# A change to a kernel

A Trainium2 kernel in Tile. Each change is traced through the code before it is run; then its result is given, and at the end why.

## The inputs

From the reference program:

~~~python
D_MODEL = 1024
BATCH = 1
SEQ = 2048
DEPTH = 1
CHUNK = 64
N_MIXERS = 4
N_HEADS = 16
HEAD_DIM = D_MODEL // N_HEADS
SB_BLOCK = 128
GMLP_BLOCK = 128
GMLP_WIDTH = 2 * D_MODEL
GMLP_GROUPS = 8
CONV_WIDTH = 3
BAND_CHUNKS = 8
REL_CLIP = 128
D_FF = -(-8 * D_MODEL // (3 * 256)) * 256
EPS = 1e-6
kernel_name = "hybrid_chunk_causal_trunk"
_drawn_inputs = setup_inputs
def setup_inputs(seed: int = 0) -> dict:
    key = jax.random.key(seed)
    ks = jax.random.split(key, 21)
    na, nb, ncv, nd = (_n_layers_of(m) for m in range(N_MIXERS))
    D = D_MODEL
    nrm = lambda k, shape: jax.random.normal(k, shape, jnp.float32)
    return {
        "x": nrm(ks[0], (BATCH, SEQ, D)),
        "c": nrm(ks[1], (BATCH, D)),
        "ada_w": _dense(ks[2], (DEPTH, D, 6 * D), D, 0.5),
        "ada_b": 0.02 * nrm(ks[3], (DEPTH, 6 * D)),
        "norm_g": 1.0 + 0.1 * nrm(ks[4], (DEPTH, 4, D)),
        "ffn_w_in": _dense(ks[5], (DEPTH, D, 2 * D_FF), D),
        "ffn_w_out": _dense(ks[6], (DEPTH, D_FF, D), D_FF),
        "sb_w_qkv": _dense(ks[7], (na, D, 3 * D), D),
        "sb_w_o": _dense(ks[8], (na, D, D), D),
        "sg_w_in": _dense(ks[9], (nb, D, 2 * GMLP_WIDTH), D),
        "sg_ln_g": 1.0 + 0.1 * nrm(ks[10], (nb, GMLP_WIDTH)),
        "sg_w_s": _dense(ks[11], (nb, GMLP_GROUPS, GMLP_BLOCK, GMLP_BLOCK), GMLP_BLOCK),
        "sg_bias": 1.0 + 0.1 * nrm(ks[12], (nb, GMLP_GROUPS, GMLP_BLOCK)),
        "sg_w_out": _dense(ks[13], (nb, GMLP_WIDTH, D), GMLP_WIDTH),
        "sc_w_in": _dense(ks[14], (ncv, D, 3 * D), D),
        "sc_conv_w": _dense(ks[15], (ncv, CONV_WIDTH, D), CONV_WIDTH),
        "sc_w_out": _dense(ks[16], (ncv, D, D), D),
        "cb_w_qkv": _dense(ks[17], (nd, D, 3 * D), D),
        "cb_rel_bias": 0.5 * nrm(ks[18], (nd, N_HEADS, 2 * REL_CLIP + 1)),
        "cb_w_o": _dense(ks[19], (nd, D, D), D),
    }
def setup_inputs(seed=0):
    import zlib
    import numpy as np
    out = dict(_drawn_inputs(seed))
    spreads = {}
    factors = {}
    for name, (base, spread) in spreads.items():
        noise = np.random.default_rng([zlib.crc32(name.encode()), seed]).standard_normal(out[name].shape)
        drawn = base * np.exp(spread * noise) if base else spread * noise
        out[name] = __import__('jax').numpy.asarray(drawn.astype(out[name].dtype))
    for name, factor in factors.items():
        out[name] = (out[name] * factor).astype(out[name].dtype)
    return out
~~~

## The kernel

This version passes the check below. Parts that the changes do not touch are left out, as marked.

~~~python
from contextlib import ExitStack
from itertools import count
import concourse.bass as bass
import concourse.tile as tile
from concourse import mybir
from concourse.masks import make_identity
from concourse._compat import with_exitstack
F32 = mybir.dt.float32
F32R = mybir.dt.float32r
AF = mybir.ActivationFunctionType
ALU = mybir.AluOpType
PSUM = bass.MemoryType.PSUM
DRAM = bass.MemoryType.DRAM
P = 128
D = 1024
S = 2048
KC = D // P
NH = 16
HD = 64
NPAIR = NH // 2
BT = 512
NB = S // BT
FF = 2816
FC = FF // P
EPS = 1e-6
QK_SCALE = HD ** -0.5
PARKED = (1, 0)
STEPS = [(p, b) for p in range(NPAIR) for b in range(NB)]
STEPS.insert(1, STEPS.pop(STEPS.index(PARKED)))
EARLY = STEPS[:2]
VGAP = 2
BY_COLUMNS = 1
def value_halves(p, b):
    if p == NPAIR - 1 or (p, b) == PARKED:
        return []
    if p == 0 or (p, b) == (2, PARKED[1]):
        return [0, 1]
    return [p % 2 ^ 1]
def value_group(p):
    return (p + 1) // 2
def slices_of(p, b):
    return 2 * KC + KC * len(value_halves(p, b)) + VGAP
SLICES = [0, 0] + [slices_of(p, b) for p, b in STEPS[2:]]
# ... lines 44 to 46 left out
def needs():
    weight = 0.0
    for p in range(NPAIR):
        for b in range(NB):
            at = STEPS.index((p, b)) if (p, b) != PARKED else STEPS.index((p, 1)) - 1
            yield weight, sum(SLICES[: at + 1]) + 1 + MARGIN
            weight += 8 * (b + DIAG_WEIGHT)
def pace_points():
    hull = [(0.0, AHEAD)]
    for point in list(needs())[2:]:
        while len(hull) > 1:
# ... lines 58 to 60 left out
            hull.pop()
        hull.append(point)
    return hull
PACE = pace_points()
def pace(weight):
    for (w0, n0), (w1, n1) in zip(PACE, PACE[1:]):
        if weight <= w1:
            break
# ... lines 69 to 75 stand in the diff
    [("av", 9), ("score", 0), ("proj", 0), ("turn", 6), ("turn", 5),
     ("sig", 0), ("stick", 0), ("high", 6), ("low", 6)],
    [("av", 9), ("score", 0), ("proj", 0), ("high", 6), ("low", 6), ("sig", 0), ("stick", 0)],
]
# ... lines 80 to 86 stand in the diff
    (2, 1, 4): [("square", 2, 0)],
    (2, 1, 5): [("square", 2, 1)],
    (2, 1, 6): [("square", 2, 2)],
    (2, 1, 7): [("square", 2, 3), ("scale", 2, 0), ("scale", 2, 1)],
    (2, 0, 0): [("scale", 2, 2), ("load", 3)],
# ... lines 92 to 99 left out
}
NORM_AT = {
    None: [], 1: [],
    2: [(0, 6), (2, 2), (3, 2), (3, 4), (3, 6)],
# ... lines 104 to 113 stand in the diff
        for tag, gap in PLACES:
            if gap:
                pool = ctx.enter_context(tc.tile_pool(name=f"gap_{tag}", bufs=1))
                self.of[f"gap_{tag}"] = pool
                tc.nc.vector.memset(pool.tile([P, gap // 4], F32, name=f"gap_{tag}"), 0.0)
            self.of[tag] = ctx.enter_context(tc.tile_pool(name=f"at_{tag}", bufs=1))
        self.rest = ctx.enter_context(tc.tile_pool(name="rest", bufs=1))
    def tile(self, shape, dtype, name, tag, bufs):
        return self.of.get(tag, self.rest).tile(shape, dtype, name=name, tag=tag, bufs=bufs)
@with_exitstack
def hybrid_trunk_kernel(
# ... lines 125 to 137 left out
    wv: bass.AP,
# ... lines 139 to 142 left out
):
    nc = tc.nc
    const = ctx.enter_context(tc.tile_pool(name="const", bufs=1))
    dram = ctx.enter_context(tc.tile_pool(name="dram", bufs=1, space=DRAM))
# ... lines 147 to 163 left out
    gate_rows = dram.tile([2, P, D], F32, name="gate_rows")
    q_park = dram.tile([P, 2, BT], F32, name="q_park")
    k_park = dram.tile([P, 2, BT], F32, name="k_park")
    v_s = {
        (p, b): dram.tile([P, 4, 2, 2, HD], F32, name=f"v_s{p}_{b}")
        for p in range(NPAIR) for b in range(NB) if (p, b) != EARLY[0]
    }
    h_s = [dram.tile([P, KC, 2, BT], F32, name=f"h_s{b}") for b in range(NB)]
    o_s = [dram.tile([2, NPAIR, P, BT], F32, name=f"o_s{b}") for b in range(NB)]
    wo_s = [dram.tile([P, KC, 2, BT], F32, name=f"wo_s{half}") for half in range(2)]
    x1_s = dram.tile([S, D], F32, name="x1_s")
    h2_s = [dram.tile([P, KC, BT], F32, name=f"h2_s{b}") for b in range(NB)]
    h2_t = [dram.tile([P, 4, KC // 2, BT], F32, name=f"h2_t{s}") for s in range(NB // 2)]
    act_s = {
        (product, s): dram.tile([P, 4, FC // 2, P], F32, name=f"act_s{product}_{s}")
        for product in range(1, 8) for s in range(NB // 2)
# ... lines 180 to 182 left out
        nc.scalar.activation(junk, src, AF.Square, accum_out=ssq)
# ... lines 184 to 189 left out
        nc.tensor.matmul(acc, lhs[0], rhs[0], start=first, stop=False, **kw)
        nc.tensor.matmul(acc, lhs[0], rhs[1], start=False, stop=False, **kw)
        nc.tensor.matmul(acc, lhs[1], rhs[0], start=False, stop=last, **kw)
    att = Places(ctx, tc)
    zps = ctx.enter_context(tc.tile_pool(name="zps", bufs=3, space=PSUM))
# ... lines 195 to 201 left out
    weights, keys, values, queries = {}, {}, {}, {}
# ... lines 203 to 209 left out
        hl = att.tile([P, 2, KC, P], F32R, name=f"w{p}_{t}", tag="wkq", bufs=BUFS["wkq"])
# ... lines 211 to 213 left out
    def load_value_weights(g, half, tag="wraw"):
# ... lines 215 to 218 left out
        hl = att.tile([P, 2, KC // 2, 2 * P], F32R, name=f"wv{g}_{half}", tag="wv", bufs=BUFS["wv"])
# ... lines 220 to 224 left out
        hl = value_weights(g, half)
# ... lines 226 to 253 left out
    def ada_done(seg, ps, which, ks=slice(0, KC)):
# ... lines 255 to 265 left out
    def late_modulation(segs, tag, n, ahead, waits, pool, ptag, acc_tag="tmp", rows_tag="wraw", settle=3, pace=1, inside=None):
        chunks = [(seg, half, k0) for seg in segs for half in range(2) for k0 in range(0, KC, n)]
        loaded = []
        def load():
            if len(loaded) < len(chunks):
                loaded.append(ada_load(*chunks[len(loaded)], n, tag, BUFS[tag]))
        for _ in range(ahead):
            load()
        for at, (seg, half, k0) in enumerate(chunks):
            if ahead == 0 or at == 0:
                if ahead == 0:
                    load()
                for _ in range(waits):
                    yield
            if k0 == 0:
                acc = att.tile([P, BT], F32, name=f"aacc{seg}_{half}", tag=acc_tag, bufs=BUFS[acc_tag])
            for i in range(n):
                ada_add(acc, loaded[at], k0, i, k0 + i == 0)
                for _ in range(pace):
                    yield
            if ahead:
                load()
            if k0 + n < KC:
                continue
# ... lines 290 to 293 left out
            for _ in range(settle):
                yield
            while inside and slice_at[0] not in inside:
                yield
            ps = pool.tile([P, BT], F32, name=f"ap{seg}_{half}", tag=ptag)
            if seg in (2, 5):
                nc.tensor.matmul(ps, ones, acc, start=True, stop=True)
                nc.vector.tensor_tensor(rows[:, 0], ps, rows[:, 0], op=ALU.add)
# ... lines 302 to 307 left out
            yield
    x_tiles, x_norm, x_rstd, x_cols, x_row = {}, {}, {}, {}, {}
    x_places = {}
    def x_load(b, *which, tag="v"):
        for i in which or range(4):
            r0 = b * BT + i * P
            if b == 3 and i > 1:
                if i == 2:
                    x_places[b] = att.tile([P, 2, D], F32, name=f"x{b}_{i}", tag="qt", bufs=BUFS["qt"])
                tok = x_places[b][:, i % 2]
            else:
                tok = att.tile([P, D], F32, name=f"x{b}_{i}", tag=tag, bufs=BUFS[tag])
            nc.sync.dma_start(tok, x[r0 : r0 + P])
            x_tiles[b, i] = tok
    def cols_load(b, *which):
        for m in which or range(KC // 2):
            cols = att.tile([P, 2, BT], F32, name=f"xc{b}_{m}", tag="kt", bufs=BUFS["kt"])
            nc.sync.dma_start(cols, xt[b // 2, :, 2 * m : 2 * m + 2])
            x_cols[b, 2 * m], x_cols[b, 2 * m + 1] = cols[:, 0], cols[:, 1]
    def x_square(b, i):
        junk = x_tiles[b, i]
        if b == 0:
# ... lines 330 to 336 stand in the diff
        tok = x_tiles.pop((b, i))
        if b > 0:
            x_norm[b, i] = tok
        nc.vector.tensor_scalar(x_norm[b, i], tok, x_rstd.pop((b, i)), None, op0=ALU.mult)
    def x_spread(b, i):
        nc.vector.tensor_scalar(x_tiles[b, i][:, :P], ones, x_rstd.pop((b, i)), None, op0=ALU.mult)
    def x_share(b):
        pool, tag = (tps, "t") if b < 2 else (accps, "acc")
        pt = pool.tile([P, BT], F32, name=f"xr{b}", tag=tag)
        for i in range(4):
            tok = x_tiles.pop((b, i))
            nc.tensor.transpose(pt[:, i * P : (i + 1) * P], tok[:, :P], ident)
        x_row[b] = pt
        if b > 1:
            x_row[b] = att.tile([P, BT], F32, name=f"xv{b}", tag="tmp", bufs=BUFS["tmp"])
            nc.scalar.copy(x_row[b], pt)
    x_do = {
        "load": lambda b: x_load(b, tag="wraw"), "cols": cols_load, "square": x_square, "scale": x_scale,
# ... lines 355 to 374 left out
    def modulate(hl, b, k):
        gain, add = g_eff[:, 0, k : k + 1], mod[:, 0, k : k + 1]
        if b not in BY_FEATURES:
            u = att.tile([P, BT], F32, name=f"hf{b}_{k}", tag="tmp", bufs=BUFS["tmp"])
            nc.scalar.activation(u, x_turn(b, k), AF.Identity, bias=add, scale=gain)
            nc.vector.tensor_copy(hl[:, 0], u)
            nc.vector.tensor_tensor(hl[:, 1], u, f32(hl[:, 0]), op=ALU.subtract)
            return
        u = x_cols.pop((b, k))
        if k % 2 == 0 or b == 1:
            nc.scalar.activation(hl[:, 0], u, AF.Identity, bias=add)
            nc.vector.scalar_tensor_tensor(
                hl[:, 1], u, add, f32(hl[:, 0]), op0=ALU.add, op1=ALU.subtract
            )
        else:
            nc.scalar.activation(u, u, AF.Identity, bias=add, scale=gain)
# ... lines 391 to 403 stand in the diff
            return
        if k % 2 == 0:
            ht = att.tile([P, 2, 2, BT], F32R, name=f"ht0_{b}_{k // 2}", tag="ht", bufs=BUFS["ht"])
            norm_h.setdefault(b, []).extend([ht[:, 0], ht[:, 1]])
            norm_tile[b] = ht
        for ahead in range(0 if k == 0 else k + 2, min(k + 3, KC)):
            scale_cols(b, ahead)
        modulate(norm_h[b][k], b, k)
        if k % 2 == 1:
            out_of = h_s[b][:, k - 1 : k + 1], f32(norm_tile[b])
            if b == 1 and k < 4:
# ... lines 415 to 421 stand in the diff
        for e in range(2):
            for part in range(2):
                nc.sync.dma_start(
                    f32(kt[part * HD : (part + 1) * HD, e]), k_park[e * HD : (e + 1) * HD, part]
                )
        qt = att.tile([P, 2, 2, BT], F32R, name=f"qt{p}_{b}", tag="qt", bufs=BUFS["qt"])
        for e in range(2):
            for half in range(2):
                nc.sync.dma_start(
                    f32(qt[half * HD : (half + 1) * HD, e]), q_park[e * HD : (e + 1) * HD]
                )
        v = att.tile([P, 4, 2, 2, HD], F32R, name=f"v{p}_{b}", tag="v", bufs=BUFS["v"])
        nc.sync.dma_start(f32(v), v_s[p, b])
        keys[p, b], queries[p, b], values[p, b] = kt, qt, v
    def project(at):
        p, b = STEPS[at]
        begun = at < 2
        parked = (p, b) == PARKED
# ... lines 440 to 446 stand in the diff
                    first_norm(1, 2 + (t == 0))
                return first_acc[p, t]
            acc = accps.tile([P, BT], F32, name=f"pj{p}_{b}_{t}", tag="acc")
            for k in range(KC):
                if t == 1 and p == 0:
                    first_norm(b, NORM_IN_KEYS[b].get(k, KC))
                for what, *which in X_AT.get((at, t, k), []):
                    x_do[what](*which)
# ... lines 455 to 460 stand in the diff
                else:
                    value_product(acc, value_group(p), h, t - 2, k)
                slice_at[0] = k
                yield
            return acc
        halves_of_v = value_halves(p, b)
        def ready_weights(t, k):
            first_v = t > 1 and t - 2 == halves_of_v[0]
            if b == NB - 1 and p + 1 < NPAIR:
# ... lines 470 to 475 left out
                if first_v and k == 1:
                    split_weights(p + 1, 0)
                if t == 3 and k == 4 and p + 2 < NPAIR:
                    load_value_weights(p // 2 + 1, 0)
            if STEPS[at - 1] == (p - 1, NB - 1) and p % 2 == 1 and p + 1 < NPAIR:
# ... lines 481 to 485 left out
                    split_value_weights(value_group(p), 1)
        def split(acc, tag):
            place = "wraw" if parked else "qkn"
            hl = att.tile([P, 2, BT], F32R, name=f"{tag}n{p}_{b}", tag=place, bufs=BUFS[place])
# ... lines 490 to 502 stand in the diff
            kt = att.tile([P, 2, BT], F32R, name=f"kt{p}_{b}", tag="kt", bufs=BUFS["kt"])
            for e in range(2):
                for part in range(2):
                    nc.sync.dma_start(
                        f32(kt[part * HD : (part + 1) * HD, e]), f32(n[e * HD : (e + 1) * HD, part])
# ... lines 508 to 515 stand in the diff
                nc.sync.dma_start(*out_of)
        else:
            qt = att.tile([P, 2, 2, BT], F32R, name=f"qt{p}_{b}", tag="qt", bufs=BUFS["qt"])
            for e in range(2):
                for half in range(2):
                    nc.sync.dma_start(
                        f32(qt[half * HD : (half + 1) * HD, e]), f32(n[e * HD : (e + 1) * HD])
# ... lines 523 to 534 stand in the diff
            for pair in range(2):
                nc.sync.dma_start(
                    v_s[2 * value_group(p) + pair, b][:, 2 * half : 2 * half + 2], f32(vn[:, :, pair])
# ... lines 538 to 560 stand in the diff
        for qb in range(NB)
        for e in range(2)
        for sc in range(qb, -1, -1)
    ]
    def projections():
        for at in range(len(STEPS)):
            yield from project(at)
# ... lines 568 to 577 left out
    def score(i, r):
        p, e, qb, sc = units[i]
# ... lines 580 to 589 left out
    def sigmoids(i, r):
        z = scores.pop((i, r))
        p, e, qb, sc = units[i]
# ... lines 593 to 603 left out
    def break_sticks(i, r):
        p, e, qb, sc = units[i]
        left, rest, a, n = sticks.pop((i, r))
        rev = slice(n - 1, None, -1)
        if sc == qb:
            nc.vector.tensor_tensor_scan(
                rest[:, rev], left[:, rev], begin[:, BT - n : BT][:, rev],
                initial=0.0, op0=ALU.mult, op1=ALU.add,
# ... lines 612 to 623 left out
    def turn(i, j):
        p, e, qb, sc = units[i]
# ... lines 626 to 636 left out
        hl = att.tile([P, 2, BT], F32R, name=f"aT{i}_{j}", tag="aT", bufs=BUFS["aT"])
# ... lines 638 to 640 left out
        hl, t0 = halves[i, j]
# ... lines 642 to 647 left out
        hl, t0 = halves.pop((i, j))
        if sc == qb and j == 0:
            accs[p, e, qb] = accps.tile([P, BT], F32, name=f"o{p}_{e}_{qb}", tag="acc")
        acc = accs[p, e, qb]
# ... lines 652 to 658 left out
            o = att.tile([P, BT], F32, name=f"os{p}_{e}_{qb}", tag="tmp", bufs=BUFS["tmp"])
# ... lines 660 to 666 left out
    def row_load(m):
# ... lines 668 to 676 left out
        for seg in range(2):
            src = ada_cols_first[seg] if m == BY_COLUMNS else ada_rows[m - (m > BY_COLUMNS), seg]
# ... lines 679 to 701 left out
    K_HALVES = [slice(0, KC // 2), slice(KC // 2, KC)]
    def weights_load(half, *which):
        ks = K_HALVES[half]
        for of in which:
# ... lines 706 to 713 left out
    def weights_high(half, *which):
        ks = K_HALVES[half]
        for of in which:
# ... lines 717 to 724 left out
                        att.tile([P, KC, P], F32R, name=f"w{p}_{t}_{j}", tag="aT", bufs=BUFS["aT"])
# ... lines 726 to 728 left out
                    hl = att.tile([P, 2, KC, P], F32R, name=f"w{p}_{t}", tag="wkq", bufs=BUFS["wkq"])
                    weights[p, t] = hl[:, 0], hl[:, 1]
            nc.scalar.copy(weights[p, t][0][:, ks], raws[p, t][:, ks])
    def weights_low(half, *which):
        ks = K_HALVES[half]
        for of in which:
# ... lines 735 to 756 left out
        t = att.tile([P, BT], F32, name=f"hf0_{m}", tag="tmp", bufs=BUFS["tmp"])
# ... lines 758 to 762 left out
    def high(m):
        if m % 2 == 0:
            ht = att.tile([P, 2, 2, BT], F32R, name=f"ht0_0_{m // 2}", tag="ht", bufs=BUFS["ht"])
# ... lines 766 to 769 left out
        hl = first_h[m]
# ... lines 771 to 778 left out
        for _ in range(n):
# ... lines 780 to 808 left out
    for half in range(2):
# ... lines 810 to 815 left out
    for half in range(2):
        nc.scalar.activation(c_rows[:, c_halves[half]], c_spread[half], AF.Sigmoid)
    for half in range(2):
# ... lines 819 to 829 left out
    first_acc = {
        of: accps.tile([P, BT], F32, name=f"pj0_0_{n}", tag="acc")
        for n, of in enumerate([(0, 1), (0, 0), ("v", 0)])
# ... lines 833 to 851 left out
    for n, of in enumerate([(1, 1), (1, 0), ("v", 1)]):
        first_acc[of] = zps.tile([P, BT], F32, name=f"pj1_0_{n}", tag="z")
# ... lines 854 to 939 left out
    late = late_modulation((2, 3, 4), "wraw", 2, 0, 3, accps, "acc", inside=range(2, 5))
# ... lines 941 to 943 left out
    def after(slices, fn, *args):
        tasks.append((now + slices, next(serial), fn, args))
# ... lines 946 to 963 left out
    HALVES = [slice(0, BT), slice(BT, D)]
    def mean_square(ssq, tag):
        ms = att.tile([P, 1], F32, name=f"{tag}_ms", tag="rms_ms", bufs=4)
        nc.vector.tensor_scalar(ms, ssq[0], 1.0 / D, EPS, op0=ALU.mult, op1=ALU.add)
        ms2 = att.tile([P, 1], F32, name=f"{tag}_ms2", tag="rms_ms2", bufs=4)
        nc.vector.scalar_tensor_tensor(ms2, ssq[1], 1.0 / D, ms, op0=ALU.mult, op1=ALU.add)
# ... lines 970 to 972 left out
    def sum_squares(src, tag):
        junk = att.tile([P, BT], F32, name=f"{tag}_junk", tag="tmp", bufs=BUFS["tmp"])
        ssq = att.tile([P, 1], F32, name=f"{tag}_ssq", tag="rms_ssq", bufs=10)
        nc.scalar.activation(junk, src, AF.Square, accum_out=ssq)
        return ssq
    x1_tiles, x1_norm, y_ps, y_gated, y_ssq, y_rstd = {}, {}, {}, {}, {}, {}
    def x1_load(b, i):
        r0 = b * BT + i * P
        xt = att.tile([P, D], F32, name=f"xr{b}_{i}", tag="aT", bufs=BUFS["aT"])
        nc.sync.dma_start(xt, x[r0 : r0 + P])
        x1_tiles[b, i] = xt
    def y_square(b, i, half):
        acc = y_ps.pop((b, i, half))
        y_ssq[b, i, half] = sum_squares(acc, f"y{b}_{i}_{half}")
        if (b, half) == (0, 0):
# ... lines 988 to 994 stand in the diff
        y_gated[b, i, half] = t
    y_held = {}
    def y_gate(i):
        t = y_gated[0, i, 0]
        nc.vector.tensor_tensor(t, t, gate[0], op=ALU.mult)
    def y_norm(b, i):
        y_rstd[b, i] = mean_square([y_ssq.pop((b, i, h)) for h in range(2)], f"y{b}_{i}")
    def x1_add(b, i):
        rstd, x1 = y_rstd.pop((b, i)), x1_tiles[b, i]
        for half, sl in enumerate(HALVES):
            nc.vector.scalar_tensor_tensor(
                x1[:, sl], y_gated.pop((b, i, half)), rstd, x1[:, sl], op0=ALU.mult, op1=ALU.add
# ... lines 1007 to 1009 left out
    def x1_square(b, i):
        ssq = [sum_squares(x1_tiles[b, i][:, sl], f"x1{b}_{i}_{h}") for h, sl in enumerate(HALVES)]
        y_rstd[b, i] = mean_square(ssq, f"x1{b}_{i}")
    def x1_scale(b, i):
        rstd, x1 = y_rstd.pop((b, i)), x1_tiles.pop((b, i))
        for half, sl in enumerate(HALVES):
# ... lines 1016 to 1018 left out
    def h2_turn(b, k):
# ... lines 1020 to 1025 left out
        full = att.tile([P, BT], F32, name=f"h2f{b}_{k}", tag="tmp", bufs=BUFS["tmp"])
        nc.scalar.activation(
            full, pt, AF.Identity, bias=shift[:, 1, k : k + 1], scale=g_eff[:, 1, k : k + 1]
        )
        nc.sync.dma_start(h2_s[b][:, k], full)
    o_parts, o_sum, o_split = {}, {}, {}
    def o_load(b, k):
        tag = "qt" if b else "wraw"
# ... lines 1034 to 1051 stand in the diff
        for half, sl in enumerate(HALVES):
            for k in range(KC):
                raw = att.tile([P, BT], F32, name=f"wor{half}_{k}", tag="tmp", bufs=BUFS["tmp"])
                nc.sync.dma_start(raw, wo[k][:, sl])
                yield
                yield
                hl = att.tile([P, 2, BT], F32R, name=f"wos{half}_{k}", tag="qkn", bufs=BUFS["qkn"])
                nc.scalar.copy(hl[:, 0], raw)
                nc.gpsimd.tensor_tensor(hl[:, 1], raw, f32(hl[:, 0]), op=ALU.subtract)
                yield
                nc.sync.dma_start(wo_s[half][:, k], f32(hl))
                yield
    def wo_load(half, k2, tag):
        hl = att.tile([P, 2, 2, BT], F32R, name=f"wo{half}_{k2}", tag=tag, bufs=BUFS[tag])
        nc.sync.dma_start(f32(hl), wo_s[half][:, 2 * k2 : 2 * k2 + 2])
        w_o[half, 2 * k2], w_o[half, 2 * k2 + 1] = hl[:, 0], hl[:, 1]
    def lead_in(first, end):
        for n in range(first, end + 3):
            if n < end:
                o_load(0, n)
            if first <= n - 2 < end:
                o_add(0, n - 2)
# ... lines 1074 to 1079 stand in the diff
            nc.sync.dma_start(tiles[half], gate_rows[which, :, sl])
    def out_projection(b):
        tiles = [(i, half) for i in range(4) for half in range(2)]
        if b in (0, NB - 1):
            tiles.sort(key=lambda t: t[1])
        for at, (i, half) in enumerate(tiles):
            y_ps[b, i, half] = bank("x", at % (4 if b else 2), f"y{b}_{i}_{half}")
            for k in range(KC):
                ts = slice(i * P, (i + 1) * P)
                mm3(
                    y_ps[b, i, half], (o_split[b, k][:, 0, ts], o_split[b, k][:, 1, ts]),
# ... lines 1091 to 1094 left out
                yield
            after(1, y_square, b, i, half)
            if half == 0:
                continue
# ... lines 1099 to 1101 left out
            held = LAST_HELD if (b, i) == (NB - 1, 3) else 0
# ... lines 1103 to 1107 left out
    def beside_out(b, n):
        first, step = (32, 3) if b == 0 else (0, 4)
        if b + 1 < NB and n >= first and (n - first) % step == 0 and (n - first) // step < KC + 3:
            at = (n - first) // step
            if at < KC:
                o_load(b + 1, at)
            if 2 <= at < KC + 2:
                o_add(b + 1, at - 2)
            if 3 <= at:
                o_prep(b + 1, at - 3)
# ... lines 1118 to 1121 left out
        if 0 < b < NB - 1 and n % 16 == 8:
            x1_load(*divmod(4 * b + n // 16 + 1, 4))
        if b == NB - 2 and n >= 38 and (n - 38) % 4 == 0 and (n - 38) // 4 < H4:
            kt = (n - 38) // 4
            sums_load(0, kt)
            for at in range(4):
                after(10 + 2 * at, sums_make, 0, kt, at)
            after(20, sums_store, 0, kt)
        if b == NB - 1:
# ... lines 1131 to 1142 left out
            for product, add, split in ((1, 0, 33), (5, 34, 36), (6, 37, 41), (3, 40, 45), (7, 43, 0)):
                if n == add > 0:
# ... lines 1145 to 1154 left out
    ahead_of_wo = lead_in(0, 6)
    lead_from = 4 * units.index((NPAIR - 1, 0, 1, 1))
    first_out = None
    project_to(AHEAD - EAGER)
    for s in range(4 * len(units) + last):
        if s % 4 == 0 and s // 4 < len(units):
            p, e, qb, sc = units[s // 4]
            at = STEPS.index((p, qb)) if (p, qb) != PARKED else STEPS.index((p, 1)) - 1
# ... lines 1163 to 1167 left out
        if s >= lead_from and s % WO_STEP == 0:
            next(ahead_of_wo, None)
        if done == sum(SLICES):
            if first_out is None:
                first_out = out_projection(0)
                for k2, tag in enumerate(("ht", "ht", "ht", "ht")):
# ... lines 1174 to 1185 stand in the diff
            if stage == "proj":
                i = min(s // 4, len(units) - 1)
                weight += DIAG_WEIGHT if units[i][2] == units[i][3] else 1.0
                project_to(pace(weight) - max(0, EAGER - 1 - s))
            elif 0 <= s - delay < 4 * len(units):
                stages[stage](*divmod(s - delay, 4))
    H4 = KC // 2
# ... lines 1193 to 1199 stand in the diff
    sums_t = {}
    def sums_load(s, kt):
        if s == 0:
            tag = "qt" if kt < 3 else "wkq"
            t = att.tile([P, 4, BT], F32, name=f"ts{s}_{kt}", tag=tag, bufs=BUFS[tag])
            for j in range(2):
                nc.sync.dma_start(
                    t[:, 2 * j : 2 * j + 2],
                    h2_s[2 * s + j].rearrange("p (h k) t -> p k h t", h=2)[:, kt],
                )
            sums_t[s, kt] = [t[:, i] for i in range(4)]
            return
        sums_t[s, kt] = []
        for j in range(2):
            t = att.tile([P, 2, BT], F32, name=f"ts{s}_{kt}_{j}", tag="aT", bufs=BUFS["aT"])
            nc.sync.dma_start(t, h2_s[2 * s + j].rearrange("p (h k) t -> p k h t", h=2)[:, kt])
            sums_t[s, kt] += [t[:, 0], t[:, 1]]
    def sums_make(s, kt, at):
        lo0, hi0, lo1, hi1 = sums_t[s, kt]
        to, a, b, op = [
            (hi1, hi1, lo1, ALU.subtract), (lo1, lo1, lo0, ALU.subtract),
            (lo0, hi1, lo0, ALU.add), (hi0, hi0, lo0, ALU.subtract),
        ][at]
        nc.vector.tensor_tensor(to, a, b, op=op)
    def sums_store(s, kt):
        for i, t in enumerate(sums_t.pop((s, kt))):
            nc.sync.dma_start(h2_t[s][:, i, kt], t)
    def right_source(s, product, k2):
        lo, hi = slice(2 * k2, 2 * k2 + 2), slice(H4 + 2 * k2, H4 + 2 * k2 + 2)
# ... lines 1229 to 1233 left out
    def right_alloc(s, m):
        tags = RIGHT_TAGS[m]
        if len(tags) == 2:
            right_parts[s, m] = [
                att.tile([P, 2, BT], F32R, name=f"r{s}_{m}_{j}", tag=t, bufs=BUFS[t])
                for j, t in enumerate(tags)
# ... lines 1240 to 1243 left out
    def right_load(s, m):
        product, k2 = PRODUCTS[m // 2], m % 2
        src = right_source(s, product, k2)
        right_alloc(s, m)
        for j, hl in enumerate(right_parts[s, m]):
            nc.sync.dma_start(f32(hl[:, 1]), src[:, j])
    def right_split(s, m):
        product, k2 = PRODUCTS[m // 2], m % 2
        for j, hl in enumerate(right_parts.pop((s, m))):
            raw = f32(hl[:, 1])
            nc.scalar.copy(hl[:, 0], raw)
            nc.vector.tensor_tensor(hl[:, 1], raw, f32(hl[:, 0]), op=ALU.subtract)
            right[s, product, 2 * k2 + j] = hl
    groups = [(s, f if s == 0 else FC - 1 - f) for s in range(NB // 2) for f in range(FC)]
    left_raw, left_sum, left_pair, left = {}, {}, {}, {}
    def left_load(n):
        for t, tag in enumerate(("wraw", "qkn")):
# ... lines 1261 to 1263 left out
    def left_add(n, product):
        g, u = left_raw[n, 0], left_raw[n, 1]
        g_lo, g_hi, u_lo, u_hi = g[:, :H4], g[:, H4:], u[:, :H4], u[:, H4:]
        a, b, op = {
            5: lambda: (u_lo, u_hi, ALU.add),
            6: lambda: (left_sum[n, 5], g_lo, ALU.subtract),
            3: lambda: (g_hi, left_sum[n, 6], ALU.subtract),
            7: lambda: (g_lo, u_lo, ALU.subtract),
        }[product]()
        t = att.tile([P, H4, P], F32, name=f"ls{n}_{product}", tag="tmp", bufs=BUFS["tmp"])
        nc.vector.tensor_tensor(t, a, b, op=op)
        left_sum[n, product] = t
    def left_split(n, product):
        pair = next(i for i, ps in enumerate(PAIRS) if product in ps)
        j = PAIRS[pair].index(product)
        if j == 0:
            tag = "wv" if (n, pair) == (0, 0) else "ht"
            left_pair[n, pair] = att.tile(
                [P, 2, 2, H4, P], F32R, name=f"l{n}_{pair}", tag=tag, bufs=BUFS[tag]
            )
        hl = left_pair[n, pair][:, j]
        g, u = left_raw[n, 0], left_raw[n, 1]
        src = {1: g[:, :H4], 2: g[:, H4:], 4: u[:, H4:]}.get(product)
        if src is None:
            src = left_sum.get((n, product))
        nc.scalar.copy(hl[:, 0], src)
        nc.vector.tensor_tensor(hl[:, 1], src, f32(hl[:, 0]), op=ALU.subtract)
        left[n, product] = hl
    GO = FC // 2
    OUT_PRODUCTS = [1, 2, 5, 6, 4, 7, 3]
    out_steps = [(at, s, i) for at in range(7) for s in range(NB // 2) for i in range(4)]
# ... lines 1295 to 1297 left out
    def a_load(m):
        at, s, i = out_steps[m]
        src = act_s[OUT_PRODUCTS[at], s][:, i]
        parts = [
            att.tile([P, 2, n, P], F32R, name=f"ol{m}_{t}", tag=t, bufs=BUFS[t])
            for t, n in (("qt", GQ), ("aT", GO - GQ))
        ]
        nc.sync.dma_start(f32(parts[0][:, 1]), src[:, :GQ])
        nc.sync.dma_start(f32(parts[1][:, 1]), src[:, GQ:])
        left_out[m] = parts
    def a_split(m):
        for hl in left_out[m]:
            nc.scalar.copy(hl[:, 0], f32(hl[:, 1]))
            nc.gpsimd.tensor_tensor(hl[:, 1], f32(hl[:, 1]), f32(hl[:, 0]), op=ALU.subtract)
    def block(which):
        return "eo".index(which[0]), "cd".index(which[1])
    def b_load(at, g, which):
        par, half = block(which)
# ... lines 1316 to 1318 left out
    def chain_tile(version, g):
        if g < 8 and g % 2 == 0:
            tag = ("wraw", "qkn")[g // 2 % 2]
            t = att.tile([P, 2, BT], F32, name=f"ch{version}_{g}", tag=tag, bufs=BUFS[tag])
            chain[g], chain[g + 1] = t[:, 0], t[:, 1]
        elif g >= 8:
            chain[g] = att.tile([P, BT], F32, name=f"ch{version}_{g}", tag="tmp", bufs=BUFS["tmp"])
    def chain_load(version, g, which):
        chain_tile(version, g)
        par, half = block(which)
        nc.sync.dma_start(chain[g], wout[half, g, :, par])
    def chain_make(at, g):
        raw = out_raw.pop((at, g))
        a, b = (raw, chain[g]) if OUT_PRODUCTS[at] in (6, 4) else (chain[g], raw)
# ... lines 1333 to 1339 stand in the diff
        right_out[at, g] = hl
    for b in range(NB):
        if b == 1:
            nc.scalar.activation(spare, mhalf, AF.Silu)
# ... lines 1344 to 1346 left out
    def keep(src, name, tag):
        t = att.tile([P, BT], F32, name=name, tag=tag, bufs=BUFS[tag])
        nc.scalar.copy(t, src)
        return t
    def put_act(product, s, f, src):
        nc.sync.dma_start(act_s[product, s][:, :, f // 2], src.rearrange("p (i t) -> p i t", i=4))
    acts = {}
    def act_sum(s, f, name):
        a, b, op = {
            "S1": ("1e", "1o", ALU.add), "S3": ("0e", "1e", ALU.subtract),
            "S2": ("S1", "0e", ALU.subtract), "S4": ("0o", "S2", ALU.subtract),
# ... lines 1358 to 1380 left out
    def taken(n, product, banks_of):
# ... lines 1382 to 1389 left out
        elif product == 3:
            gate1 = got[n, 6]
            nc.vector.tensor_tensor(gate1, y, gate1, op=ALU.add)
            nc.scalar.activation(gate1, gate1, AF.Silu)
        elif product == 7:
            up1 = got[n, 5]
            nc.vector.tensor_tensor(up1, x, up1, op=ALU.add)
        elif product == 2:
            gate0 = got[n, 1]
            nc.vector.tensor_tensor(gate0, w, gate0, op=ALU.add)
            nc.scalar.activation(gate0, gate0, AF.Silu)
            gate1, up1 = got.pop((n, 6)), got.pop((n, 5))
            tag = "a" if n else "aT"
# ... lines 1403 to 1421 left out
    for n, (s, f) in enumerate(groups):
# ... lines 1423 to 1425 left out
        for at, product in enumerate(PRODUCTS):
            acc = banks_of[{1: 0, 6: 0, 7: 0, 4: 0, 5: 1, 3: 1, 2: 2}[product]]
            for k in range(H4):
# ... lines 1429 to 1446 left out
                if s == 0 and 4 <= f < 4 + 2 * H4:
                    kt, second = divmod(f - 4, 2)
# ... lines 1449 to 1472 left out
    def take(m, acc, sl=slice(0, BT)):
        at, s, i = out_steps[m]
# ... lines 1475 to 1481 left out
        for to, add in {
            2: [(1, 0)], 5: [(2, 0)], 6: [(0, 0), (2, 2)], 4: [(0, 0)], 7: [(0, 0), (3, 2)], 3: [(2, 2)],
        }[product]:
            nc.vector.tensor_tensor(t[:, to, sl], acc, t[:, add, sl], op=ALU.add)
    ROW = {0: (1, 2), 1: (0, 3)}
    def end_square(s, i, j, half, sl=slice(0, BT)):
        n = sl.stop - sl.start
        junk = att.tile([P, BT], F32, name=f"ej{s}_{i}_{j}_{half}_{sl.start}", tag="a", bufs=BUFS["a"])
        ssq = att.tile([P, 1], F32, name=f"es{s}_{i}_{j}_{half}_{sl.start}", tag="rms_ssq", bufs=10)
        src = totals[s, i][:, ROW[j][half], sl]
# ... lines 1492 to 1494 left out
    def end_mean(s, i, j):
        parts = end_ssq[s, i, j]
# ... lines 1497 to 1512 left out
        for half, sl in enumerate(HALVES):
# ... lines 1514 to 1519 left out
        for half, sl in enumerate(HALVES):
# ... lines 1521 to 1552 left out
    for at in range(7):
# ... lines 1554 to 1556 left out
    for m, (at, s, i) in enumerate(out_steps):
        product = OUT_PRODUCTS[at]
        parts = [slice(0, BT)] if m + 1 < len(out_steps) else [slice(0, BT // 2), slice(BT // 2, BT)]
# ... lines 1560 to 1597 left out
def kernel(**inputs):
# ... lines 1599 to 1626 left out
    for name, a in laid.items():
        a = np.ascontiguousarray(a)
        arrays[f"in_{name}"] = a
        args.append(
            nc.dram_tensor(f"in_{name}", a.shape, mybir.dt.from_np(a.dtype), kind="ExternalInput").ap()
        )
    args.append(nc.dram_tensor("out", (S, D), F32, kind="ExternalOutput").ap())
# ... lines 1634 to 1637 left out
~~~

## The check

Each version is built for the chip and then run in the instruction-level simulator with its race detector on. The run must end, and the outputs must be finite and agree with the reference within bounds. A version can fail by a data race, a semaphore race, a deadlock, NaN or inf, wrong values, a read of memory that it has not written, or a refusal by the build. The simulator fills memory that was never written with NaN and refuses most reads of bytes that still belong to an earlier tile. Tile gives a tile its slot at its first write; tiles of one tag take their slots in the order in which the code first writes them, while other ready work may be reordered; a deadlock over slots is found when the kernel is built.

## Change 1, to the kernel above

~~~diff
--- before.py
+++ after.py
@@ -69,7 +69,7 @@
     return n0 + (weight - w0) * (n1 - n0) / (w1 - w0)
 EAGER = 12
 BUFS = {
-    "ht": 5, "wkq": 2, "wv": 2, "qt": 3, "kt": 7, "v": 7, "aT": 4, "qkn": 2, "wraw": 2,
+    "ht": 5, "wkq": 2, "wv": 2, "qt": 3, "kt": 7, "v": 6, "vn": 1, "aT": 4, "qkn": 2, "wraw": 2,
     "tmp": 4, "w": 3, "a": 10,
 }
 ORDER_IN_SLOT = [
@@ -80,7 +80,6 @@
 LATE_FROM, LATE_STEP = 120, 2
 SPLIT_FROM, SPLIT_STEP = 160, 4
 WO_STEP = 3
-OUT_BEFORE = 28
 H2_STEP = 3
 BY_FEATURES = (1, 3)
 X_AT = {
@@ -104,10 +103,11 @@
     3: [(0, 4), (0, 7), (3, 2), (3, 4), (3, 6)],
 }
 NORM_IN_KEYS = {1: {0: 4, 1: 5, 2: 6, 3: 7}, 2: {0: 5, 1: 6, 3: 7}, 3: {0: 5, 1: 6, 3: 7}}
+H_FETCH_AT = [0, 2, 4, 6]
 LAST_HELD = 30
 def f32(ap):
     return ap.bitcast(F32)
-PLACES = [("ht", 64), ("qt", 0), ("v", 0), ("kt", 0), ("wkq", 0), ("wv", 0), ("aT", 0), ("wraw", 0), ("qkn", 0), ("tmp", 0), ("a", 0)]
+PLACES = [("ht", 64), ("qt", 0), ("v", 0), ("vn", 0), ("kt", 0), ("wkq", 0), ("wv", 0), ("aT", 0), ("wraw", 0), ("qkn", 0), ("tmp", 0), ("a", 0)]
 class Places:
     def __init__(self, ctx, tc):
         self.of = {}
@@ -330,7 +330,7 @@
             junk = x_norm[b, i] = att.tile([P, D], F32, name=f"xn{b}_{i}", tag="kt", bufs=BUFS["kt"])
         elif b == 2:
             if i == 0:
-                x_places["junk"] = att.tile([P, D], F32, name=f"xj{b}", tag="v", bufs=BUFS["v"])
+                x_places["junk"] = att.tile([P, D], F32, name=f"xj{b}", tag="aT", bufs=BUFS["aT"])
             junk = x_places["junk"]
         x_rstd[b, i] = rms_scale(att, x_tiles[b, i], f"n0_{b}_{i}", junk=junk)
     def x_scale(b, i):
@@ -391,13 +391,14 @@
             nc.scalar.copy(hl[:, 0], u)
             eng = nc.gpsimd if b == NB - 1 else nc.vector
             eng.tensor_tensor(hl[:, 1], u, f32(hl[:, 0]), op=ALU.subtract)
-    def h_load(p, b):
-        h = []
-        for k2 in range(KC // 2):
-            ht = att.tile([P, 2, 2, BT], F32R, name=f"ht{p}_{b}_{k2}", tag="ht", bufs=BUFS["ht"])
-            nc.sync.dma_start(f32(ht), h_s[b][:, 2 * k2 : 2 * k2 + 2])
-            h += [ht[:, 0], ht[:, 1]]
-        return h
+    fetched = {}
+    def h_fetch(p, b, k2):
+        h = fetched.setdefault((p, b), [])
+        if len(h) > 2 * k2:
+            return
+        ht = att.tile([P, 2, 2, BT], F32R, name=f"ht{p}_{b}_{k2}", tag="ht", bufs=BUFS["ht"])
+        nc.sync.dma_start(f32(ht), h_s[b][:, 2 * k2 : 2 * k2 + 2])
+        h += [ht[:, 0], ht[:, 1]]
     norm_h, norm_tile, held = {0: []}, {}, []
     def first_norm(b, k):
         if b is None or k >= KC:
@@ -415,7 +416,6 @@
                 held.append(out_of)
             else:
                 nc.sync.dma_start(*out_of)
-    first_v = []
     def unpark():
         p, b = PARKED
         kt = att.tile([P, 2, BT], F32R, name=f"kt{p}_{b}", tag="kt", bufs=BUFS["kt"])
@@ -440,7 +440,13 @@
         nb = STEPS[at + 1][1] if at + 1 < len(STEPS) and STEPS[at + 1][0] == 0 else None
         if STEPS[at] == (PARKED[0], 1):
             unpark()
-        h = norm_h[b] if p == 0 or parked else h_load(p, b)
+        if p > 0 and not parked:
+            for k2 in range(KC // 2):
+                h_fetch(p, b, k2)
+        h = norm_h[b] if p == 0 or parked else fetched.pop((p, b))
+        after_this = STEPS[at + 1] if at + 1 < len(STEPS) and STEPS[at + 1][0] > 0 else None
+        last_t = 2 + value_halves(p, b)[-1] if value_halves(p, b) else 0
+        closing = (p, b) == (NPAIR - 1, NB - 1)
         def product(t):
             if begun:
                 if at == 0:
@@ -455,6 +461,10 @@
                 if (t, k) in NORM_AT[nb]:
                     first_norm(nb, NORM_AT[nb].index((t, k)))
                 ready_weights(t, k)
+                if closing and t == 0 and k in (3, 6):
+                    o_load(0, 6 + (k == 6))
+                if t == last_t and k in H_FETCH_AT and after_this:
+                    h_fetch(*after_this, H_FETCH_AT.index(k))
                 if t < 2:
                     w = weights[p, t]
                     mm3(acc, (w[0][:, k], w[1][:, k]), (h[k][:, 0], h[k][:, 1]), k == 0, k == KC - 1)
@@ -490,13 +500,13 @@
             nc.scalar.copy(hl[:, 0], acc)
             nc.vector.tensor_tensor(hl[:, 1], acc, f32(hl[:, 0]), op=ALU.subtract)
             return hl
-        closing = (p, b) == (NPAIR - 1, NB - 1)
         if closing:
             wo_load(0, 0, "wv")
             wo_load(0, 1, "ht")
+            wo_load(0, 2, "wv")
         n = split((yield from product(1)), "k")
         if closing:
-            wo_load(0, 2, "wv")
+            wo_load(0, 3, "wkq")
         if parked:
             nc.sync.dma_start(k_park, f32(n))
         else:
@@ -508,8 +518,6 @@
                     )
             keys[p, b] = kt
         n = split((yield from product(0)), "q")
-        if closing:
-            wo_load(0, 3, "wkq")
         if parked:
             nc.sync.dma_start(q_park, f32(n))
             for out_of in held:
@@ -523,12 +531,15 @@
                     )
             queries[p, b] = qt
         if begun:
-            take_first_values(at)
+            take_values(0, at, first_acc["v", at])
             return
         for half in halves_of_v:
             acc = yield from product(2 + half)
+            if p == 0:
+                take_values(b, half, acc)
+                continue
             acc = acc.rearrange("p (n d) -> p n d", d=HD)
-            vn = att.tile([P, 2, 2, 2, 2, HD], F32R, name=f"vn{p}_{b}_{half}", tag="qkn", bufs=BUFS["qkn"])
+            vn = att.tile([P, 2, 2, 2, 2, HD], F32R, name=f"vn{p}_{b}_{half}", tag="vn", bufs=BUFS["vn"])
             to = vn.rearrange("p i q e a d -> p (i q e) a d")
             nc.scalar.copy(to[:, :, 0], acc)
             nc.vector.tensor_tensor(to[:, :, 1], acc, f32(to[:, :, 0]), op=ALU.subtract)
@@ -538,23 +549,24 @@
                 )
         for _ in range(VGAP):
             yield
-        v = att.tile([P, 4, 2, 2, HD], F32R, name=f"v{p}_{b}", tag="v", bufs=BUFS["v"])
-        nc.sync.dma_start(f32(v), v_s[p, b])
-        values[p, b] = v
-    def take_first_values(half):
-        acc = first_acc["v", half].rearrange("p (i q e d) -> p i q e d", q=2, e=2, d=HD)
+        if p > 0:
+            v = att.tile([P, 4, 2, 2, HD], F32R, name=f"v{p}_{b}", tag="v", bufs=BUFS["v"])
+            nc.sync.dma_start(f32(v), v_s[p, b])
+            values[p, b] = v
+    def take_values(b, half, acc):
+        acc = acc.rearrange("p (i q f) -> p i q f", q=2, f=P)
+        if half == 0:
+            for pair, tag in enumerate(("v", "vn")):
+                values[pair, b] = att.tile(
+                    [P, 4, 2, 2, HD], F32R, name=f"v{pair}_{b}", tag=tag, bufs=BUFS[tag]
+                )
         for pair in range(2):
-            if half == 0:
-                first_v.append(
-                    att.tile([P, 4, 2, 2, HD], F32R, name=f"v{pair}_0", tag="v", bufs=BUFS["v"])
-                )
-            to = first_v[pair][:, 2 * half : 2 * half + 2]
-            for i in range(2):
-                nc.scalar.copy(to[:, i, :, 0], acc[:, i, pair])
-                nc.vector.tensor_tensor(to[:, i, :, 1], acc[:, i, pair], f32(to[:, i, :, 0]), op=ALU.subtract)
+            src = acc[:, :, pair].rearrange("p i (e d) -> p i e d", d=HD)
+            to = values[pair, b][:, 2 * half : 2 * half + 2]
+            nc.scalar.copy(to[:, :, :, 0], src)
+            nc.vector.tensor_tensor(to[:, :, :, 1], src, f32(to[:, :, :, 0]), op=ALU.subtract)
         if half == 1:
-            values[EARLY[0]] = first_v[0]
-            nc.sync.dma_start(v_s[PARKED], f32(first_v[1]))
+            nc.sync.dma_start(v_s[1, b], f32(values.pop((1, b))))
     units = [
         (p, e, qb, sc)
         for p in range(NPAIR)
@@ -988,7 +1000,7 @@
             if i % 2 == 0:
                 y_held[i] = att.tile([P, 2, BT], F32, name=f"yh{i}", tag="wraw", bufs=BUFS["wraw"])
             t = y_held[i - i % 2][:, i % 2]
-            nc.vector.tensor_copy(t, acc)
+            nc.scalar.copy(t, acc)
         else:
             t = att.tile([P, BT], F32, name=f"yt{b}_{i}_{half}", tag="a", bufs=BUFS["a"])
             nc.vector.tensor_tensor(t, acc, gate[half], op=ALU.mult)
@@ -1034,18 +1046,20 @@
         parts = att.tile([P, 2, BT], F32, name=f"op{b}_{k}", tag=tag, bufs=BUFS[tag])
         nc.sync.dma_start(parts, o_s[b][:, k].rearrange("a p t -> p a t"))
         o_parts[b, k] = parts
-    O_TAGS = [["kt"] * 3 + ["v"] * 3 + ["qkn"] * 2, ["kt"] * 4 + ["v"] * 4]
+    O_TAGS = [["kt"] * 3 + ["v"] * 2 + ["vn"] + ["qkn"] * 2, ["kt"] * 4 + ["v"] * 4]
     def o_add(b, k):
         parts = o_parts.pop((b, k))
         o = att.tile([P, BT], F32, name=f"of{b}_{k}", tag="tmp", bufs=BUFS["tmp"])
-        nc.vector.tensor_tensor(o, parts[:, 0], parts[:, 1], op=ALU.add)
+        eng = nc.vector if b else nc.gpsimd
+        eng.tensor_tensor(o, parts[:, 0], parts[:, 1], op=ALU.add)
         o_sum[b, k] = o
     def o_prep(b, k):
         o = o_sum.pop((b, k))
         tag = O_TAGS[b % 2][k]
         hl = att.tile([P, 2, BT], F32R, name=f"ohl{b}_{k}", tag=tag, bufs=BUFS[tag])
         nc.scalar.copy(hl[:, 0], o)
-        nc.vector.tensor_tensor(hl[:, 1], o, f32(hl[:, 0]), op=ALU.subtract)
+        eng = nc.vector if b else nc.gpsimd
+        eng.tensor_tensor(hl[:, 1], o, f32(hl[:, 0]), op=ALU.subtract)
         o_split[b, k] = hl
     w_o, gate = {}, []
     def split_wo():
@@ -1074,6 +1088,15 @@
             if first <= n - 3 < end:
                 o_prep(0, n - 3)
             yield
+    def lead_out(ks):
+        for k in ks:
+            o_add(0, k)
+        yield
+        for k in ks:
+            o_prep(0, k)
+        yield
+    def o_split_ready():
+        return all((0, k) in o_split for k in range(KC))
     def gate_load(which, tiles):
         for half, sl in enumerate(HALVES):
             tiles.append(att.tile([P, BT], F32, name=f"gate{which}_{half}", tag="w", bufs=BUFS["w"]))
@@ -1174,12 +1197,12 @@
                     wo_load(1, k2, tag)
                 for step in ahead_of_wo:
                     pass
-                ahead_of_wo = lead_in(6, KC)
+                ahead_of_wo = lead_out((6, 7))
             elif s < 4 * len(units):
                 next(ahead_of_wo, None)
             if s == 4 * len(units):
                 gate_load(0, gate)
-            if s >= 4 * len(units) - OUT_BEFORE:
+            if o_split_ready():
                 for _ in range(1 if s < 4 * len(units) else 3):
                     next(first_out, None)
         for stage, delay in ORDER_IN_SLOT[s % 2]:
@@ -1193,7 +1216,7 @@
     PRODUCTS = [1, 5, 6, 3, 7, 2, 4]
     PAIRS = [(1, 5), (6, 3), (7, 2), (4,)]
     RIGHT_TAGS = [
-        ("kt", "kt"), ("kt", "v"), ("v", "v"), ("qt",), ("qt",), ("qt",),
+        ("kt", "kt"), ("kt", "v"), ("v", "vn"), ("qt",), ("qt",), ("qt",),
         ("kt", "kt"), ("kt", "kt"), ("v", "v"), ("v", "v"),
         ("wv",), ("wkq",), ("wkq",), ("wv",),
     ]
@@ -1333,7 +1356,8 @@
         nc.vector.tensor_tensor(chain[g], a, b, op=ALU.subtract)
     def b_split(at, g):
         src = out_raw.pop((at, g)) if OUT_PRODUCTS[at] in (1, 2) else chain[g]
-        tag = "kt" if (at * GO + g) % 14 < 7 else "v"
+        n = (at * GO + g) % 14
+        tag = "kt" if n < 7 else "vn" if n == 9 else "v"
         hl = att.tile([P, 2, BT], F32R, name=f"b{at}_{g}", tag=tag, bufs=BUFS[tag])
         nc.scalar.copy(hl[:, 0], src)
         nc.vector.tensor_tensor(hl[:, 1], src, f32(hl[:, 0]), op=ALU.subtract)
~~~

### Trace

1. Hunks in order.
 - `BUFS`: "v" 7 to 6, new "vn": 1. `OUT_BEFORE` removed. `H_FETCH_AT` added. `PLACES` gains ("vn", 0).
 - `x_square`: the b = 2 junk moves from tag "v" to "aT".
 - `h_load` becomes `h_fetch`, memoised in `fetched`, tag "ht" (5 slots).
 - `first_v` removed. `project` fetches missing tiles, defines `after_this`, `last_t`, `closing`.
 - `product`: at closing, t = 0, k = 3 and 6, `o_load(0, 6)` and `o_load(0, 7)` (tag "wraw"). In `last_t`, next block's h tiles are fetched.
 - Closing `wo_load`s move earlier (tags "wv", "wkq").
 - Values: `vn` tile goes to tag "vn". `take_values` writes pair 0 to "v", pair 1 to "vn".
 - `y_square` copy goes to ScalarE. `O_TAGS`, `RIGHT_TAGS` and `b_split` tags swap one "v" for "vn". `o_add`/`o_prep` for b = 0 go to GpSimd.
 - `lead_out`, `o_split_ready` replace `lead_in(6, KC)` and the `OUT_BEFORE` gate.

2. Space. A "v" tile [P,4,2,2,64] fp32 is 4096 bytes per partition. "vn" tiles [P,2,2,2,2,64] and [P,2,BT] are also 4096. 7 × 4096 becomes 6 × 4096 + 1 × 4096, so the total does not grow.

3. `take_values` layout. Old order of acc columns is (i q e d), and the store sent `vn[:, :, pair]`, shaped [i, e, a, d], to `v_s[...][:, 2h:2h+2]`. The new code splits acc as (i q f), f = e d = 128, takes pair q, and writes `values[pair, b][:, 2h:2h+2]` at [i, e, a, d]. The mapping is the same. Is each operand legal? `to[:, :, :, 0]` is 2 × 2 × 64 in the free dims, three patterns of three free dims; the Trainium skill's scalar-operand page describes the two-tensor layout as three 3-D patterns. One input is PSUM, the other SBUF, which VectorE accepts.

4. Who writes `v_s[1, b]`? Half 1 ends with `nc.sync.dma_start(v_s[1, b], f32(values.pop((1, b))))`. For b = 0 the calls are at = 0 (half 0) and at = 1 (half 1), both through `take_values(0, at, ...)`; for b = 1..3, `halves_of_v` is [0, 1]. All four are stored before `unpark` or step (1, b) loads them. `values[0, b]` stays in SBUF, and nothing reads `v_s[0, b]` now because the load is under `if p > 0`. Pairs 2 and 3 still come from group 1: p = 1 gives half 0, p = 2 half 1, and (2, 0) gives both.

5. Does one "vn" slot block? At b = 0 vn is held from at = 0 to at = 1, and neither step reaches the `halves_of_v` loop. Then (0,1), (0,2), (0,3) each take and release it by the store. From p = 1, each half takes it and releases it after its two stores. The waits point only at earlier instructions, so no cycle forms.

6. Does "v" with 6 slots starve? Pair p holds 4 tiles until its last units; 2 remain for (p+1, 0) and (p+1, 1). The next one waits for pair p's last "av", which is traced with no dependence on it in the paced order. The tag loses both `v1_0` and the junk tile.

7. `xj2` in "aT" at (2, 1, 4). "aT" is also used for `w{p}_{t}_{j}` weights, whose selecting line is left out. Two "wkq" slots hold one pair's two projections, so the "aT" weights serve the parked pair, finished at at = 1. The junk tile is released after the four squares, so turns can follow.

8. `h_fetch` ring. A block holds 4 of 5 slots. In `last_t`: k = 0 takes the fifth; k = 2 needs tile 0, whose last readers k = 0, 1 are already issued; k = 4 needs tile 1; k = 6 needs tile 2. `last_t` is truly last: halves [0, 1] give t = 3, [] gives t = 0, which follows t = 1. at = 0 has `after_this` = (1, 0), but `begun` returns first_acc before that line. (0, 3) fetches (1, 1), reading `h_s[1]`, whose held stores went out at the parked q. At closing `after_this` is None, leaving the fifth slot for `wo_load(0, 1, "ht")`.

9. Closing `wo_load`s. "wv" has 2 slots and value weights end with (6, 3), so both are free. (0, 3) in "wkq" comes after `product(1)`, which frees w7_1. `split_wo` starts at 160, four yields per k at step 4: 64 yields, about 256 slots, ending near 416 of 640, so `wo_s` is written.

10. Early `o_load(0, 6)` and `(0, 7)`. Question: is `o_s[0][:, 7]` stored, and are loads 0..5 traced earlier? Relative to pair 7's start, units (7, e, 0, 0) cover slots 0..7; "av" has delay 9, so the store comes near 16. `lead_in(0, 6)` starts at 8, one step per 3 slots, so load 5 is near 23 to 25. Closing must finish by slot 48, `MARGIN` slices early. From (6, 3) to (7, 3) the need is 72 slices over about 80 slots, slope 0.9. k = 3 of t = 0 is about 7 slices before the end, so near slot 48 − (7 + MARGIN)/0.9, about 40 less the margin term. `MARGIN` is left out; a small margin puts both loads after load 5. If load 6 preceded load 5, two "wraw" slots could be held against the earlier adds, a deadlock risk only for a large margin.

11. `lead_out` after the drain: `o_add` 6 and 7 find `o_parts`; preps go to "qkn" (2 slots). `O_TAGS[0]` has 3 + 2 + 1 + 2 = 8 entries. With keys 4 and values 4 live: "kt" 3 + 4 = 7, "v" 2 + 4 = 6. GpSimd operands are all SBUF, which it may use.

12. `first_out` now starts around slot 43 rather than 52. Half-1 `y_square` reads `gate[half]`, filled at slot 80. Half 0 takes 32 steps and the first half-1 square comes after 40 steps, in the next one, so not before 80 for a start at 40 or later. The half-0 copy on ScalarE from PSUM is legal.

13. Later tags. Block 1 or 3 uses "kt" 4 and "v" 4; block 0 or 2 uses 3, 2 and vn: 7, 6, 1. Right tiles m = 0..2 take kt 3, v 2, vn 1 beside block 3, and m = 8, 9 take v 4 more, 6 in all. `b_split` cycles 14 with 7 kt, 6 v, 1 vn (n = 9), in the release order v, v, vn.

14. Forecast: the slot counts balance and writers precede readers. The riskiest new access is `o_load(0, 6 + (k == 6))`; it is closed by the pacing line `sum(SLICES[: at + 1]) + 1 + MARGIN`, up to the hidden margin. A pass is expected.

Verdict before the run: it passes the check (chance of passing: 77 in 100).

### Result

The version passed the check. It also gave the right result on a Trainium2 chip.

## Why change 1 passed

A near version deadlocked:

~~~text
DeadlockException: Deadlock detected!
Tile v7_3_17923 (needed by I-17924, InstDMACopy from kernel.py::553) is waiting for a slot of tag 'v' of pool 'at_v' (bufs=6); all of that tag's slots are held by ohl0_3_17533, ohl0_4_17614, ohl0_5_17694, v7_0_16390, v7_1_16849, v7_2_17353.
Tile op1_2_18910 (needed by I-18911, InstDMACopy from kernel.py::1046) is waiting for a slot of tag 'qt' of pool 'at_qt' (bufs=3); all of that tag's slots are held by op1_0_18866, op1_1_18884, qt7_3_17875.
If the tiles on a line above must be live at the same time, raise bufs= for their tag or give some of them another tag.
  line 1648, in kernel: with tile.TileContext(nc) as tc:
~~~

From that version to this one (the hunks that bear on the fault; 9 others are left out):

~~~diff
--- before.py
+++ after.py
@@ -1046,5 +1047,5 @@
         nc.sync.dma_start(parts, o_s[b][:, k].rearrange("a p t -> p a t"))
         o_parts[b, k] = parts
-    O_TAGS = [["kt"] * 3 + ["v"] * 3 + ["qkn"] * 2, ["kt"] * 4 + ["v"] * 3 + ["vn"]]
+    O_TAGS = [["kt"] * 3 + ["v"] * 2 + ["vn"] + ["qkn"] * 2, ["kt"] * 4 + ["v"] * 4]
     def o_add(b, k):
         parts = o_parts.pop((b, k))
~~~

The place that could most easily have broken is tag "v", cut from 7 slots to 6. The first six split outputs of block 0 are prepared while pair 7's values are still live. `v7_0` to `v7_3` need four "v" slots, so block 0 may hold only two. The line that ensures this is `["kt"] * 3 + ["v"] * 2 + ["vn"] + ["qkn"] * 2`: 2 + 4 = 6, and `ohl0_5` goes to "vn", which pair 7 never uses because `value_halves` returns `[]` for it.

The near version gave block 0 `["v"] * 3`, so 3 + 4 = 7 against `bufs=6`. Its message names exactly those holders: `ohl0_3`, `ohl0_4`, `ohl0_5`, `v7_0`, `v7_1`, `v7_2`, with `v7_3` waiting. None could leave: `manual_schedule` keeps TensorE in the written order, and there the last reads of the split outputs, in `out_projection(0)`, come after those of `v7_3`, and `v7_0` to `v7_2` still have reads in the qb = 3 units, also after those of `v7_3`. The "qt" line, `op1_2` behind `qt7_3`, is likely a consequence of that stall. The kernel before the change also had three "v" entries, protected by `"v": 7`.

The deciding rule, that live tiles of a tag may not exceed its bufs, is in the message. The near fault was found at build, so nothing reached a chip.

The trace in hindsight. Step 11 decided it: `"kt" 3 + 4 = 7, "v" 2 + 4 = 6`, the count that the near version exceeded by one in "v". Step 6 is loose: the third tile of pair p + 1 waits only for the last "av" that reads `v{p}_3`, in unit (p, 1, 3, 3), which comes before pair p's last "av".

Step 14 put the greatest risk on `o_load(0, 6 + (k == 6))`, while the near run broke at the "v" count. Step 10 rested on the left-out `MARGIN`, step 12's start near slot 43 on the same pacing, and step 7 on the left-out line that selects the "aT" weights. The pass settles that the early loads cause no slot deadlock in this build and that `gate[half]` is filled in time here; other margins were not run.

To carry over. When a tag loses a slot to a new tag, add up, at each phase where two users overlap, the tiles of that tag whose last readers are still to come, here block 0's split outputs beside pair 7's four value tiles, and compare the sum with the new `bufs`.
